# A change to a kernel

A Trainium2 kernel in Tile for eight cores. Each change is traced through the code before it is run; then its result is given, and at the end why.

## The inputs

From the reference program:

~~~python
D_MODEL = 1024
BATCH = 1
SEQ = 128
DEPTH = 1
DEC_BATCH = 1
DEC_SEQ = 128
PAST_LEN = 128
GRID_W = 64
D_MIX = D_MODEL
CONV_CH = D_MIX // 2
RWKV_DIM = D_MIX - CONV_CH
HEAD_DIM = 64
RWKV_HEADS = RWKV_DIM // HEAD_DIM
CONV_WIDTH = 31
DECAY_LORA = 64
ICLR_LORA = 64
GATE_LORA = 128
N_EXPERTS = 32
TOP_K = 4
D_FF = D_MODEL
SWIGLU_LIMIT = 7.0
SWIGLU_ALPHA = 1.702
ROUTE_BLOCK = 128
RMS_EPS = 1e-6
LN_EPS = 1e-5
GN_EPS = 64e-5
N_MOD = 6
IN_COLS = 2 * CONV_CH + 3 * RWKV_DIM
kernel_name = 'hybrid_conv_rwkv7_moe_diffusion_step'
~~~

## The kernel

This version passes the check below. Parts that the changes do not touch are left out, as marked.

~~~python
import numpy as np
import ml_dtypes
import concourse.bass as bass
import concourse.tile as tile
from concourse import mybir
F32 = mybir.dt.float32
BF = mybir.dt.bfloat16
AF = mybir.ActivationFunctionType
OP = mybir.AluOpType
ALL = ("core_a", "core_b", "hbm")
GROUPS = [list(range(8))]
CAP = 96
NPASS = (256 + CAP - 1) // CAP
DECAY = float(np.exp(-0.5))
def input_shard_spec():
    return {
        "state_wkv_fwd": (None, None, ALL, None, None),
        "state_wkv_bwd": (None, None, ALL, None, None),
        "conv_w": (None, None, ALL),
        "conv_b": (None, ALL),
        "rw_w0": (None, None, ALL),
        "rw_w2": (None, None, None, ALL),
# ... lines 23 to 30 left out
        "w_gu": (None, ALL, None, None),
        "b_gu": (None, ALL, None),
        "w_down": (None, ALL, None, None),
        "b_down": (None, ALL, None),
    }
def kernel(tc, ins, outs):
    nc = tc.nc
    V, S, G, T = nc.vector, nc.scalar, nc.gpsimd, nc.tensor
    nc.scalar.preload_act_table_set("natural_log_exp_and_others")
    p = np.arange(128)
    ident = (p[:, None] == p[None, :])
    u_s, u_i = p[:, None] < p[None, :], p[:, None] <= p[None, :]
    l_s, l_i = p[:, None] > p[None, :], p[:, None] >= p[None, :]
    id64 = (p[:, None] % 64) == np.arange(64)[None, :]
    sel0 = (p[:, None] % 16) == np.arange(32)[None, :]
    sel1 = (p[:, None] % 16 + 16) == np.arange(32)[None, :]
    hb = (p[:, None] % 32) == (np.arange(64)[None, :] % 32)
    bo64 = (p[:, None] // 64) == (p[None, :] // 64)
    fwd = (p < 64)
    cols = np.stack([np.where(fwd, 1.0, -1.0), np.where(fwd, 0.0, 1.0), np.where(fwd, -1.0, 0.0)], 1)
    iota = np.broadcast_to(np.arange(128)[None, :], (128, 128))
    parts = [("ident", ident), ("us", u_s), ("ui", u_i), ("ls", l_s), ("li", l_i), ("id64", id64),
             ("sel0", sel0), ("sel1", sel1), ("hb", hb), ("bo64", bo64), ("iota", iota), ("cols", cols)]
    off, blob = {}, []
    o = 0
    for n, a in parts:
        off[n] = (o, o + a.shape[1])
        o += a.shape[1]
        blob.append(a.astype(np.float32))
    ncst = o + (o % 2)
    blob = np.concatenate(blob + [np.zeros((128, ncst - o), np.float32)], 1).astype(ml_dtypes.bfloat16)
    cst_d = nc.inline_tensor(blob, name="cst")
    pid_sp = nc.sync.partition_id()
    pid_v = nc.vector.partition_id()
    pe = tc.sbuf_pool(name="pe", bufs=1)
    P = pe.__enter__()
    gu_t = [P.tile([128, 8, 2048], BF, name=f"gu{e}") for e in range(2)]
    dn_t = [P.tile([128, 8, 1024], BF, name=f"dn{e}") for e in range(2)]
    cst = P.tile([128, ncst], BF, name="cst")
    pay = P.tile([32, 1024], BF, name="pay")
    payg = P.tile([32, 32], BF, name="payg")
    allpay = P.tile([128, 2, 1024], BF, name="allpay")
    allg = P.tile([128, 2, 32], BF, name="allg")
    x1r = P.tile([64, 512], F32, name="x1r")
    ggr = P.tile([64, 512], F32, name="ggr")
    identf = P.tile([128, 128], F32, name="identf")
    onesf = P.tile([128, 128], F32, name="onesf")
    meanf = P.tile([128, 128], F32, name="meanf")
    hbf = P.tile([128, 64], F32, name="hbf")
    bgT = P.tile([128, 64], F32, name="bgT")
    bdn = P.tile([4, 1024], BF, name="bdn")
    epst = P.tile([128, 4], F32, name="epst")
    def C(n):
        return cst[:, off[n][0]:off[n][1]]
# ... lines 85 to 89 left out
    W = tp.__enter__()
    psp = tc.psum_pool(name="psA", bufs=8)
    PS = psp.__enter__()
    cnt = [0]
    def after(a, b, sync=True):
        tc.add_manual_dep(a.ins, b.ins.name, mybir.DependencyInfo(
            mybir.DependencyClass.Sync if sync else mybir.DependencyClass.NoSync, mybir.DependencyReason.DATA), reason="order")
    def ps(shape, dt=F32):
        cnt[0] += 1
        return PS.tile(shape, dt, name=f"ps{cnt[0]}", tag="ps", bufs=6)
    def px(shape, dt=F32):
        cnt[0] += 1
        return PS.tile(shape, dt, name=f"px{cnt[0]}", tag="px", bufs=2)
    def w(name, shape, dt=F32, **k):
        return W.tile(shape, dt, name=name, **k)
    def vec(name, tag):
        return W.tile([128, 256], F32, name=name, tag=tag)
    dma = nc.sync.dma_start
    ada_v = ins["ada_w"][0].rearrange("(k p) n -> p k n", p=128)
    win_v = ins["w_in"][0].rearrange("(k p) (j c) -> p k j c", p=128, j=5)
    wts = P.tile([128, 8, 704], BF, name="wts", tag="g2a")
    lora = wts[:, :, 0:384].rearrange("p k (i n) -> p k i n", i=3)
    wpr = wts[:, :, 384:704].rearrange("p k (i n) -> p k i n", i=5)
    early = P.tile([128, 8192], BF, name="early", tag="g2b")
    xr_t = early[:, 0:2048].rearrange("p (q n) -> p q n", q=2)
    adaA = early[:, 2048:4096].rearrange("p (k n) -> p k n", k=8)
    adaB = early[:, 4096:8192].rearrange("p (k n) -> p k n", k=8)
    crow = w("crow", [16, 128], BF)
    rowsA = w("rowsA", [56, 128], BF)
    R_KK, R_KA, R_W0, R_A0, R_RK, R_CB, R_CW, R_POST, R_FFN, R_PFF, R_LG, R_LB = 0, 1, 2, 3, 4, 5, 6, 37, 45, 53, 61, 69
    NR1, NR2 = 37, 77
    rows = w("rows", [NR2, 128], BF)
    rows2 = w("rows2", [40, 128], BF)
    w2b = w("w2b", [128, 2, 64], BF)
    g2b = w("g2b", [128, 64], BF)
    gnr = w("gnr", [128, 2, 64], BF)
# ... lines 126 to 128 left out
    bgr = w("bgr", [64, 128], BF)
    xo = w("xo", [32, 1024], BF)
    G.memset(rows2[:], 0.0)
    dma(out=crow[0:8, :], in_=ins["c_ctx"].rearrange("(k p) -> k p", p=128))
    dma(out=crow[8:16, :], in_=ins["c"][0].rearrange("(k p) -> k p", p=128))
    dma(out=cst[:], in_=cst_d[:])
    dma(out=adaA, in_=ada_v[:, :, bass.ds(pid_sp * 256, 256)])
    dma(out=rowsA[0:48, :], in_=ins["ada_b"][0].rearrange("(k p) -> k p", p=128))
    dma(out=rowsA[48:56, :], in_=ins["pre_mix_g"][0].rearrange("(k p) -> k p", p=128))
    for q, n in enumerate(("x_prompt", "x_sample")):
        dma(out=xr_t[:, q, :], in_=ins[n][0])
    for d in range(2):
        dma(out=lora[:, :, 0, d * 64:(d + 1) * 64], in_=ins["rw_w1"][0, d].rearrange("(k p) n -> p k n", p=128))
        dma(out=lora[:, :, 1, d * 64:(d + 1) * 64], in_=ins["rw_a1"][0, d].rearrange("(k p) n -> p k n", p=128))
    def wload(sl):
        dma(out=wpr[:, :, sl, :], in_=win_v[:, :, sl, bass.ds(pid_sp * 64, 64)])
    def dup(ap):
        return ap.unsqueeze(1).broadcast_to([ap.shape[0], 2, 64])
    def row2(r, n=1):
        return rows[r:r + n, :].rearrange("r (h c) -> r h c", h=2)
    dma(out=row2(R_KK), in_=dup(ins["rw_k_k"][0:1, :]))
    dma(out=row2(R_KA), in_=dup(ins["rw_k_a"][0:1, :]))
    dma(out=rows[R_W0:R_W0 + 1, :], in_=ins["rw_w0"][0].rearrange("h c -> (h c)").unsqueeze(0))
    dma(out=rows[R_A0:R_A0 + 1, :], in_=ins["rw_a0"][0].rearrange("h c -> (h c)").unsqueeze(0))
    wload(3)
    wload(2)
    dma(out=row2(R_RK), in_=dup(ins["rw_r_k"][0]))
    dma(out=row2(R_CB), in_=dup(ins["conv_b"][0:1, :]))
    dma(out=row2(R_CW, 31), in_=dup(ins["conv_w"][0]))
    dma(out=w2b[:, 0, :], in_=ins["rw_w2"][0].rearrange("h i c -> (h i) c"))
    dma(out=w2b[:, 1, :], in_=ins["rw_a2"][0].rearrange("h i c -> (h i) c"))
# ... lines 160 to 162 left out
    dma(out=lora[:, :, 2, :], in_=ins["rw_g1"][0].rearrange("(k p) n -> p k n", p=128))
    dma(out=s0r[:, 0, :], in_=ins["state_wkv_fwd"][0, 0, 0])
    dma(out=s0r[:, 1, :], in_=ins["state_wkv_bwd"][0, 0, 0])
    dma(out=g2b[:], in_=ins["rw_g2"][0])
    def load_gu(e, t, ks=range(8), k0=0, cols=1024):
        return [dma(out=t[:, k - k0, c:c + cols], in_=ins["w_gu"][0, e, k * 128:(k + 1) * 128, c:c + cols])
                for k in ks for c in range(0, 2048, cols)]
    def load_dn(e, t, cols=1024):
        return [dma(out=t[:, k, c:c + cols], in_=ins["w_down"][0, e, k * 128:(k + 1) * 128, c:c + cols])
                for k in range(8) for c in range(0, 1024, cols)]
    for k in range(0, 8, 2):
        dma(out=adaB[:, k:k + 2], in_=ada_v[:, k:k + 2, bass.ds(pid_sp * 512 + 2048, 512)])
    dma(out=gnr[:, 0, :], in_=ins["rw_gn_g"][0:1, :].partition_broadcast(128))
    dma(out=gnr[:, 1, :], in_=ins["rw_gn_b"][0:1, :].partition_broadcast(128))
    load_gu(0, gu_t[0], range(0, 2))
    dma(out=rows2[24:32, 0:64], in_=ins["conv_ln_g"][0].rearrange("(k p) -> k p", p=64))
    dma(out=rows2[32:40, 0:64], in_=ins["conv_ln_b"][0].rearrange("(k p) -> k p", p=64))
    for r, n in ((0, "post_mix_g"), (8, "pre_ffn_g"), (16, "post_ffn_g")):
        dma(out=rows2[r:r + 8, :], in_=ins[n][0].rearrange("(k p) -> k p", p=128))
    load_gu(0, gu_t[0], range(2, 8))
    dma(out=rtw[:], in_=ins["router_w"][0].rearrange("(k p) n -> p k n", p=128))
    dma(out=rtb[:], in_=ins["router_b"][0:1, :].partition_broadcast(32))
    for q, n in enumerate(("x_prompt", "x_sample")):
        dma(out=xo[q * 16:q * 16 + 16, :], in_=ins[n][0, bass.ds(pid_sp * 16, 16), :])
    V.memset(onesf[:], 1.0)
    V.memset(meanf[:], 1.0 / 1024)
    V.tensor_copy(identf[:], C("ident"))
    pc = ps([128, 16], BF)
    T.transpose(pc[:], crow[:], C("ident")[0:16, 0:16])
    cT = w("cT", [128, 16])
    V.tensor_copy(cT[:], pc[:])
    ce = w("ce", [128, 16])
    S.activation(ce[:], cT[:], AF.Exp, scale=-1.0)
    V.tensor_scalar(ce[:], ce[:], 1.0, None, OP.add)
    V.reciprocal(ce[:], ce[:])
# ... lines 198 to 201 left out
    V.tensor_tensor(cs[:, :, 2:4], cTv, cs[:, :, 0:2], OP.subtract)
    def mods(ada, nj, name):
        pm = px([128, nj, 4])
        for j in range(nj):
            for k in range(8):
                T.matmul(pm[:, j, :], ada[:, k, j * 128:(j + 1) * 128], cs[:, k, :], start=(k == 0), stop=(k == 7))
        mo = w(name, [128, nj, 2])
        t = w(name + "t", [128, nj, 2])
        S.copy(t[:], pm[:, :, 0:2])
        V.tensor_tensor(mo[:], t[:], pm[:, :, 2:4], OP.add)
        return mo
    def gather(dst, src, pattern, stream):
        with tc.collective(replica_groups=GROUPS, shared_outs=[dst], sems=1, stream=stream) as cc:
            (recv,) = cc.sems
            cc.remote_dma_broadcast_einops(dst, src, remote_sem=recv, repeat=pattern)
            cc.wait_inc(recv, 16, acquire=[dst])
    def a2a(dst, src, pattern, stream):
        with tc.collective(replica_groups=GROUPS, shared_outs=[dst], sems=1, stream=stream) as cc:
            (recv,) = cc.sems
            cc.remote_dma_broadcast_einops(dst, src, remote_sem=recv, rearrange=pattern)
            cc.wait_inc(recv, 16, acquire=[dst])
# ... lines 223 to 227 left out
    fvA = w("fvA", [128, 56])
# ... lines 229 to 244 left out
            V.tensor_scalar(dg[:, a, q, :], C("ident"), rsp[:, a, q:q + 1], None, OP.mult)
# ... lines 246 to 268 left out
    fv = w("fv", [128, NR2])
    fvc = V.tensor_copy(fv[:, 0:NR1], prow2[:])
    after(fvc, last_ht, False)
    def col(r):
        return fv[:, r:r + 1]
# ... lines 274 to 282 left out
    g2f = w("g2f", [128, 64])
# ... lines 284 to 302 left out
    cdg = w("cdg", [128, 31, 64], BF)
# ... lines 304 to 307 left out
    G.tensor_copy(hbf[:], C("hb"))
    def proj_multi(lhss):
        pp = [ps([128, 256]) for _ in lhss]
        for k in range(8):
            for a in range(2):
                for i, lhs in enumerate(lhss):
                    T.matmul(pp[i][:], lhs(k), hT[:, a, k, :], start=(k == 0 and a == 0), stop=(k == 7 and a == 1))
        return pp
# ... lines 316 to 327 left out
    T.matmul(p_a[:], w2f[:, 1, :], ta[:], start=True, stop=True)
    def sigmoid(out, in_, nbias, tmp=None):
        t = out if tmp is None else tmp
        if nbias is None:
            S.activation(t, in_, AF.Exp, scale=-1.0)
        else:
            S.activation(t, in_, AF.Exp, scale=-1.0, bias=nbias)
        S.activation(t, t, AF.Ln, bias=1.0)
        S.activation(out, t, AF.Exp, scale=-1.0)
# ... lines 337 to 348 left out
    V.tensor_scalar(kk[:], kf[:], col(R_KK), None, OP.mult)
    kk2 = vec("kk2", "vH")
    V.tensor_tensor(kk2[:], kk[:], kk[:], OP.mult)
    p_kn = ps([128, 256])
    T.matmul(p_kn[:], bo64f[:], kk2[:], start=True, stop=True)
    V.tensor_scalar(kk2[:], p_kn[:], 1e-24, None, OP.max)
    S.activation(kk2[:], kk2[:], AF.Ln)
    S.activation(kk2[:], kk2[:], AF.Exp, scale=-0.5)
    V.tensor_tensor(kk[:], kk[:], kk2[:], OP.mult)
    p_v = ps([128, 2, 64])
    for q in range(2):
        for k in range(8):
            for a in range(2):
                T.matmul(p_v[:, q, :], hT[:, a, k, q * 128:(q + 1) * 128], wpr[:, k, 4, :],
                         start=(k == 0 and a == 0), stop=(k == 7 and a == 1))
    vt = w("vt", [128, 2, 64])
    S.copy(vt[:], p_v[:])
    p_c, p_g = proj_multi([lambda k: wts[:, k, 384:384 + 128], lambda k: lora[:, k, 2, :]])
    pcs = vec("pcs", "vN")
    S.copy(pcs[:], p_c[:])
    sg = vec("sg", "vO")
    S.copy(sg[:], p_g[:])
    cl = vec("cl", "vA")
    ones1 = onesf[:]
    for q in range(2):
        qs = slice(q * 128, (q + 1) * 128)
        V.tensor_tensor_scan(cl[:, qs], ones1, lw[:, qs], 0.0, OP.mult, OP.add)
    tot = cl[:].rearrange("p (q t) -> p q t", q=2)[:, :, 127]
    nht = w("nht", [128, 2])
    V.tensor_scalar(nht[:], tot, -0.5, None, OP.mult)
    eh = w("eh", [128, 2])
    S.activation(eh[:], nht[:], AF.Exp, scale=-1.0)
    Y = vec("Y", "vI")
    for q in range(2):
        qs = slice(q * 128, (q + 1) * 128)
        V.tensor_scalar(Y[:, qs], cl[:, qs], nht[:, q:q + 1], sgn[:, 0:1], OP.add, OP.mult)
    gm = vec("gm", "vH")
    em = vec("em", "vB")
    V.scalar_tensor_tensor(gm[:], lw[:], sgn[:, 1:2], Y[:], OP.mult, OP.add)
    V.scalar_tensor_tensor(em[:], lw[:], sgn[:, 2:3], Y[:], OP.mult, OP.add)
# ... lines 389 to 398 left out
    def q3(t):
        return t[:].rearrange("p (q t) -> p q t", q=2)
    V.scalar_tensor_tensor(ar[:, :, 0, :], q3(kk), -1.0, q3(eE), OP.mult, OP.mult)
    bt = vec("bt", "vL")
    V.tensor_tensor(bt[:], kk[:], av[:], OP.mult)
    V.tensor_tensor(bt[:], bt[:], eN[:], OP.mult)
    kt = vec("kt", "vM")
# ... lines 406 to 410 left out
    for q in range(2):
        T.matmul(p_bc[:, q:q + 1], rkd[:, q * 128:(q + 1) * 128], rkc[:], start=True, stop=True)
    bc = w("bc", [128, 2])
    V.tensor_copy(bc[:], p_bc[:])
    ps0 = ps([128, 64], BF)
    T.transpose(ps0[:], s0r[:].rearrange("i d j -> i (d j)"), C("ident")[0:64, 0:64])
    s0s = w("s0s", [128, 64])
    V.tensor_scalar(s0s[:], ps0[:], eh[:, 1:2], None, OP.mult)
    s0b = w("s0b", [128, 2, 64])
    G.memset(s0b[:], 0.0)
    for h in range(2):
        hs = slice(h * 64, h * 64 + 64)
        G.tensor_copy(s0b[hs, h, :], s0s[hs, :])
    wo = P.tile([128, 8, 1024], BF, name="wo", tag="g2a")
    for i in range(2):
        v = ins["w_out"][0, i * 512:(i + 1) * 512, :].rearrange("(r p) n -> p r n", p=64)
        for r in range(0, 8, 2):
            dma(out=wo[i * 64:(i + 1) * 64, r:r + 2], in_=v[:, r:r + 2])
    dma(out=bgr[:], in_=ins["b_gu"][0].rearrange("e (m p) -> (e m) p", p=128))
    dma(out=bdn[:], in_=ins["b_down"][0])
    load_dn(0, dn_t[0])
    load_gu(1, gu_t[1], cols=512)
    def bR(ap, n=8):
        return ap.unsqueeze(1).broadcast_to([ap.shape[0], n, ap.shape[1]])
    MT = w("MTt", [128, 2, 2, 2, 2, 128], tag="MT")
    slv = w("slvt", [128, 2048], tag="slv")
    TX = slv[:, 0:1024].rearrange("p (q a d x n) -> p q a d x n", q=2, a=2, d=2, x=2)
    PP = slv[:, 1024:1536].rearrange("p (q a d n) -> p q a d n", q=2, a=2, d=2)
    PD = slv[:, 1536:1792].rearrange("p (q d n) -> p q d n", q=2, d=2)
    Z = slv[:, 1792:2048].rearrange("p (q d n) -> p q d n", q=2, d=2)
    hb_ = [slice(0, 64), slice(64, 128)]
    for d in range(2):
        hs = hb_[d]
        pb = ps([128, 2, 2, 128])
        pA = ps([128, 2, 64])
        for q in range(2):
            T.matmul(pb[:, q].rearrange("p a t -> p (a t)"), bt[hs, q * 128:(q + 1) * 128], ar[hs, q].rearrange("p a t -> p (a t)"), start=True, stop=True)
        for q in range(2):
            for h in range(2):
# ... lines 450 to 498 left out
    U = w("U", [128, 2, 2, 64])
    def half(d, src, first):
        h = d if first else 1 - d
        r = hb_[h]
        pu = ps([128, 2, 64])
        for q in range(2):
            T.matmul(pu[r, q], TX[r, q, 0, d, 1, :], src[r, q, d, :], start=True, stop=True)
        if d:
            S.copy(U[r, :, d, :], pu[r])
        else:
            V.tensor_copy(U[r, :, d, :], pu[r])
    for d in range(2):
# ... lines 511 to 513 left out
        pu = ps([128, 2, 64])
        for q in range(2):
            T.matmul(pu[r1, q], MT[r0, d, 0, q, 0, r1], U[r0, q, d, :], start=True, stop=True)
        V.tensor_tensor(Z[r1, :, d, :], Z[r1, :, d, :], pu[r1], OP.add)
    for d in range(2):
        half(d, Z, False)
    sgt = vec("sgt", "vP")
    S.activation(sgt[0:64, :], pcs[64:128, :], AF.Exp, scale=-1.0)
    S.activation(sgt[0:64, :], sgt[0:64, :], AF.Ln, bias=1.0)
    S.activation(sgt[0:64, :], sgt[0:64, :], AF.Exp, scale=-1.0)
    uf = W.tile([64, 256], F32, name="uf", tag="vA")
    G.tensor_tensor(uf[:], pcs[0:64, :], sgt[0:64, :], OP.mult)
    up = w("up", [128, 4, 94], BF)
    G.memset(up[:], 0.0)
    tl = w("tl", [64, 256], BF)
    th = w("th", [64, 256], BF)
    S.copy(th[:], uf[:])
    V.tensor_tensor(tl[:], uf[:], th[:], OP.subtract)
    for src, r in ((th, slice(0, 64)), (tl, slice(64, 128))):
        G.tensor_copy(up[r, 0, 15:94], src[:, 0:79])
        G.tensor_copy(up[r, 1, 0:79], src[:, 49:128])
        G.tensor_copy(up[r, 2:4, 15:79], src[:, 128:256].rearrange("p (s t) -> p s t", s=2))
    p_cv = px([128, 4, 64])
    for tp_ in range(31):
        cs_ = slice((tp_ % 2) * 64, (tp_ % 2) * 64 + 64)
        T.matmul(p_cv[cs_], cdg[:, tp_, :], up[:, :, tp_:tp_ + 64], start=(tp_ < 2), stop=(tp_ >= 29))
    cvs = W.tile([64, 8, 2, 16], F32, name="cvs", tag="vB")
    cvo = W.tile([64, 256], F32, name="cvo", tag="vC")
    S.activation(cvo[:], p_cv[64:128].rearrange("p a b -> p (a b)"), AF.Identity, bias=fv[0:64, R_CB:R_CB + 1])
    def qst(ap):
        return ap.rearrange("p (q s t) -> p s q t", q=2, s=8)
    V.tensor_tensor(cvs[:], qst(p_cv[0:64].rearrange("p a b -> p (a b)")), qst(cvo[:]), OP.add)
    prow3 = px([128, 40], BF)
    T.transpose(prow3[:], rows2[:], C("ident")[0:40, 0:40])
    V.tensor_copy(fv[:, NR1:NR2], prow3[:])
    cve = w("cve", [64, 8, 32])
    a2a(cve[:], cvs[:].rearrange("p s q t -> p (s q t)"), "R p (S t) -> S p R t", "c")
    sigmoid(sg[:], sg[:], None)
    p_gt = px([128, 2, 64])
    for q in range(2):
        T.matmul(p_gt[:, q, :], sg[:, q * 128:(q + 1) * 128], g2f[:], start=True, stop=True)
    gg = w("gg", [128, 2, 64])
    gb = w("gb", [128, 2, 64])
    V.tensor_tensor(gg[:], p_gt[:], gnr[:, 0, :].unsqueeze(1).broadcast_to([128, 2, 64]), OP.mult)
    for q in range(2):
        V.scalar_tensor_tensor(gb[:, q, :], vt[:, q, :], bc[:, q:q + 1], gnr[:, 1, :], OP.mult, OP.add)
    V.tensor_tensor(gb[:], gb[:], p_gt[:], OP.mult)
    mB = mods(adaB, 4, "mB")
    mgr = w("mgr", [128, 8, 8])
    gather(mgr[:], mB[:].rearrange("p j s -> p (j s)"), "R p f -> S p R f", "b")
    mg = w("mg", [128, 4, 8, 2])
    V.tensor_tensor(mg[:].rearrange("p j c s -> p (j c) s"), mgr[:].rearrange("p r (m s) -> p (r m) s", m=4),
                    fvA[:, 16:48].unsqueeze(2).broadcast_to([128, 32, 2]), OP.add)
    def fcol(r):
        return fv[:, r:r + 8].unsqueeze(2).broadcast_to([128, 8, 2])
    gg1 = w("gg1", [128, 8, 2])
    V.tensor_tensor(gg1[:], mg[:, 0], fcol(R_POST), OP.mult)
    gs2 = w("gs2", [128, 8, 2])
    V.scalar_tensor_tensor(gs2[:], mg[:, 2], 1.0, fcol(R_FFN), OP.add, OP.mult)
    gg2 = w("gg2", [128, 8, 2])
    V.tensor_tensor(gg2[:], mg[:, 3], fcol(R_PFF), OP.mult)
    po_pre = w("po_pre", [128, 2, 64])
    p_pre = px([128, 2, 64])
    for q in range(2):
        T.matmul(p_pre[:, q], MT[:, 0, 1, q, 1, :], vt[:, q, :], start=True, stop=False)
        T.matmul(p_pre[:, q], MT[:, 1, 1, q, 1, :], vt[:, q, :], start=False, stop=(q == 0))
        if q == 1:
            T.matmul(p_pre[:, q], ar[:, 1, 1, :], s0s[:], start=False, stop=True)
    S.copy(po_pre[:], p_pre[:])
    p_xo = px([128, 8, 32], BF)
    for c in range(8):
        T.transpose(p_xo[:, c, :], xo[:, c * 128:(c + 1) * 128], C("ident")[0:32, 0:32])
    xoT = W.tile([128, 8, 2, 16], F32, name="xoT", tag="vG")
    V.tensor_copy(xoT[:].rearrange("p c q t -> p c (q t)"), p_xo[:])
    p_bg = px([128, 64], BF)
    T.transpose(p_bg[:], bgr[:], C("ident")[0:64, 0:64])
    V.tensor_copy(bgT[:], p_bg[:])
    p_u = ps([128, 2, 64])
    for q in range(2):
        for d in range(2):
            T.matmul(p_u[:, q], MT[:, d, 0, q, 1, :], U[:, q, d, :], start=(d == 0), stop=(d == 1))
    po = w("po", [128, 2, 64])
    V.tensor_tensor(po[:], p_u[:], po_pre[:], OP.add)
# ... lines 597 to 601 left out
    grs = w("grs", [128, 2])
    S.activation(grs[:], mv[:, :, 1], AF.Ln, bias=epst[:, 2:3])
    S.activation(grs[:], grs[:], AF.Exp, scale=-0.5)
    on = w("on", [128, 2, 64])
    for q in range(2):
# ... lines 607 to 613 left out
    csq = W.tile([64, 8, 32], F32, name="csq", tag="vD")
# ... lines 615 to 639 left out
        src = p_ot[q * 64:(q + 1) * 64, :].rearrange("p (r t) -> p r t", r=8)
        S.copy(mix_in[64:128, 0, :, q * 16:(q + 1) * 16], src)
        V.tensor_tensor(mix_in[64:128, 1, :, q * 16:(q + 1) * 16], src, mix_in[64:128, 0, :, q * 16:(q + 1) * 16], OP.subtract)
    gu2b = P.tile([128, 4, 2048], BF, name="gu2b", tag="g2b")
    load_gu(2, gu2b, range(4, 8), 4, cols=512)
    p_mx = ps([128, 8, 32])
    for m in range(8):
        for r in range(8):
            for a in range(2):
                T.matmul(p_mx[:, m, :], wo[:, r, m * 128:(m + 1) * 128], mix_in[:, a, r, :],
                         start=(r == 0 and a == 0), stop=(r == 7 and a == 1))
    def rms_bcast(src, name):
        sq = w(name + "sq", [128, 8, 32], tag="vA")
        S.activation(sq[:], src, AF.Square)
        s1 = w(name + "s1", [128, 32])
        V.tensor_reduce(s1[:], sq[:].rearrange("p c t -> p t c"), mybir.AxisListType.X, OP.add)
        pq = ps([128, 32])
        T.matmul(pq[:], meanf[:], s1[:], start=True, stop=True)
        rs = w(name + "rs", [128, 32])
        S.activation(rs[:], pq[:], AF.Ln, bias=epst[:, 0:1])
        S.activation(rs[:], rs[:], AF.Exp, scale=-0.5)
        return rs
    def b16(ap):
        return ap.unsqueeze(3).broadcast_to([128, 8, 2, 16])
    def cqt(ap):
        return ap.rearrange("p c (q t) -> p c q t", q=2)
    x1 = W.tile([128, 8, 2, 16], F32, name="x1", tag="vH")
    x1f = x1[:].rearrange("p c q t -> p c (q t)")
# ... lines 668 to 677 left out
    h2p = w("h2p", [128, 8, 32], BF)
    S.copy(h2p[:], h2f)
    p_lg = ps([32, 32])
    for c in range(8):
        T.matmul(p_lg[:], h2f[:, c, :], rtf[:, c, :], start=(c == 0), stop=(c == 7))
    p_ht = ps([32, 8, 128], BF)
    for c in range(8):
        T.transpose(p_ht[:, c, :], h2p[:, c, :], C("ident"))
    S.copy(pay[:, 0:512], p_ht[:, 0:4].rearrange("p c d -> p (c d)"))
    V.tensor_copy(pay[:, 512:1024], p_ht[:, 4:8].rearrange("p c d -> p (c d)"))
    lg = w("lg", [32, 32])
    V.tensor_tensor(lg[:], p_lg[:], rtb[:], OP.add)
    m8 = w("m8", [32, 8])
    V.max(m8[:], lg[:])
    nm = w("nm", [32, 1])
    V.tensor_scalar(nm[:], m8[:, 0:1], -1.0, None, OP.mult)
    ex = w("ex", [32, 32])
    S.activation(ex[:], lg[:], AF.Exp, bias=nm[:])
    gs = w("gs", [32, 1])
    V.scalar_tensor_tensor(ex[:], lg[:], m8[:, 3:4], ex[:], OP.is_ge, OP.mult, accum_out=gs[:])
    V.reciprocal(gs[:], gs[:])
    V.tensor_scalar(payg[:], ex[:], gs[:], None, OP.mult)
    with tc.collective(replica_groups=GROUPS, shared_outs=[allpay[:], allg[:]], sems=2, stream="p") as cc:
        r1, r2 = cc.sems
        for q in range(2):
            cc.remote_dma_broadcast_einops(allpay[:, q, :], pay[q * 16:q * 16 + 16, :], remote_sem=r1, repeat="R t f -> S (R t) f")
        for q in range(2):
            cc.remote_dma_broadcast_einops(allg[:, q, :], payg[q * 16:q * 16 + 16, :], remote_sem=r2, repeat="R t f -> S (R t) f")
        cc.wait_inc(r2, 32, acquire=[allg[:]])
        cc.wait_inc(r1, 32, acquire=[allpay[:]])
    x4 = w("x4", [128, 2, 4, 2, 32], tag="cdg")
    for h in range(2):
        V.tensor_copy(x4[:, 0, :, h, :], x1f[:, h * 4:h * 4 + 4, :])
        G.tensor_copy(x4[:, 1, :, h, :].rearrange("p c (q t) -> p c q t", q=2), gg2[:, h * 4:h * 4 + 4, :].unsqueeze(3).broadcast_to([128, 4, 2, 16]))
    for i, dst in ((0, x1r), (1, ggr)):
        p_x = ps([64, 4, 128])
        for c in range(4):
            T.transpose(p_x[:, c, :], x4[:, i, c].rearrange("p h t -> p (h t)"), identf[:])
        S.copy(dst[:], p_x[:].rearrange("p c d -> p (c d)"))
    fs = w("fs", [128, 2, 128], tag="vE")
    V.tensor_scalar(fs[:, 0, :], bt[:, 0:128], eh[:, 0:1], None, OP.mult)
    V.tensor_scalar(fs[:, 1, :], kt[:, 0:128], eh[:, 0:1], None, OP.mult)
    p_fs = ps([128, 2, 128])
    for i in range(2):
        T.transpose(p_fs[:, i, :], fs[:, i, :], identf[:])
    fst = w("fst", [128, 2, 128], tag="vF")
    S.copy(fst[:], p_fs[:])
    p_sf = ps([64, 2, 64])
    for d in range(2):
        T.matmul(p_sf[:, d, :], U[:, 0, d, :], fst[:, 0, d * 64:(d + 1) * 64], start=True, stop=False)
        T.matmul(p_sf[:, d, :], vt[:, 0, :], fst[:, 1, d * 64:(d + 1) * 64], start=False, stop=True)
    sfo = w("sfo", [64, 128], BF)
    S.copy(sfo[:], p_sf[:].rearrange("p d j -> p (d j)"))
    sfg = P.tile([64, 8, 128], BF, name="sfg")
    gather(sfg[:], sfo[:], "R p f -> S p R f", "s")
    psp.__exit__(None, None, None)
    tp.__exit__(None, None, None)
    xp = tc.sbuf_pool(name="exp", bufs=1, reuse_waits="tile")
    X = xp.__enter__()
    dn_t.append(X.tile([128, 8, 1024], BF, name="dn2"))
    py_p = tc.psum_pool(name="psY", bufs=1)
    PY = py_p.__enter__()
    pw_p = tc.psum_pool(name="psW", bufs=4)
    PW = pw_p.__enter__()
    def pw(shape, dt=F32):
        cnt[0] += 1
        return PW.tile(shape, dt, name=f"pw{cnt[0]}", tag="pw")
    y = [[PY.tile([128, 512], F32, name=f"y{q}{h}") for h in range(2)] for q in range(2)]
    gown = X.tile([128, 2, 4], F32, name="gown")
    gall = allg
    gcp = V.tensor_copy(gown[:], gall[:, :, bass.ds(pid_v * 4, 4)])
    gu2a = P.tile([128, 4, 2048], BF, name="gu2a", tag="g2a")
# ... lines 750 to 752 left out
    sel = X.tile([128, 2, 4], BF, name="sel")
    V.tensor_scalar(sel[:], gown[:], 0.0, None, OP.is_gt)
    selc = X.tile([128, 2, 4], F32, name="selc")
    V.tensor_copy(selc[:], sel[:])
    onesb = X.tile([128, 128], BF, name="onesb")
# ... lines 758 to 764 left out
    rk = X.tile([128, 3, 4], F32, name="rk")
    V.tensor_copy(rk[:], p_rk2[:])
    def select(j, Pt, e, val):
        for q in range(2):
            r = rk[:, q, e]
            if j:
                rt = X.tile([128, 1], F32, name=f"rt{j}", tag="rt", bufs=2)
                V.tensor_scalar(rt[:], r, float(j * CAP), None, OP.subtract)
                r = rt[:]
            V.tensor_scalar(Pt[:, q, :], C("iota")[:, 0:CAP], r, val[:, q, e], OP.is_equal, OP.mult)
    def gather_tokens(Pt, xge):
        for hh in range(2):
            pg = pw([128, 4, CAP])
            for c in range(4):
                cc_ = (hh * 4 + c) * 128
                for q in range(2):
                    T.matmul(pg[:, c, :], allpay[:, q, cc_:cc_ + 128], Pt[:, q, :], start=(q == 0), stop=(q == 1))
            if hh:
                V.tensor_copy(xge[:, 4:8, :], pg[:])
            else:
                S.copy(xge[:, 0:4, :], pg[:])
    def scatter_mat(Pt, pgte):
        p_pt = pw([CAP, 2, 128], BF)
        for q in range(2):
            T.transpose(p_pt[:, q, :], Pt[:, q, :], C("ident"))
        S.copy(pgte, p_pt[:])
    sig = []
    def expert(gu, dn, xge, Pt, pgte, bias, last, nm, nxt=None):
        act = X.tile([128, 8, CAP], BF, name=f"act{nm}", tag="act", bufs=2)
        for hf in range(2):
            pgl = [pw([128, 4, CAP]) for _ in range(2)]
            for gl in range(2):
                for mi in range(4):
                    m = gl * 8 + hf * 4 + mi
                    for k in range(8):
                        T.matmul(pgl[gl][:, mi, :], gu(k, m), xge[:, k, :], start=(k == 0), stop=(k == 7))
            g = X.tile([128, 4, CAP], BF, name=f"g{nm}{hf}", tag="g", bufs=2)
            l = X.tile([128, 4, CAP], BF, name=f"l{nm}{hf}", tag="l", bufs=2)
            sgm = X.tile([128, 4, CAP], BF, name=f"sgm{nm}{hf}", tag="sgm", bufs=2)
            V.tensor_tensor(g[:], pgl[0][:], bias(0, hf), OP.add)
            V.tensor_scalar(g[:], g[:], 7.0, None, OP.min)
            sig.append(S.activation(sgm[:], g[:], AF.Sigmoid, scale=1.702))
            V.tensor_tensor(l[:], pgl[1][:], bias(1, hf), OP.add)
            V.tensor_scalar(l[:], l[:], 7.0, -7.0, OP.min, OP.max)
            V.scalar_tensor_tensor(l[:], l[:], 1.0, g[:], OP.add, OP.mult)
            V.tensor_tensor(act[:, hf * 4:hf * 4 + 4, :], l[:], sgm[:], OP.mult)
        if nxt is not None:
            gather_tokens(Pm[:, nxt], xg[:, nxt])
        scatter_mat(Pt, pgte)
        oe = X.tile([CAP, 1024], BF, name=f"oe{nm}", tag="oe", bufs=2)
        for h in range(2):
            pd = pw([CAP, 512])
            for k in range(8):
                T.matmul(pd[:], act[:, k, :], dn[:, k, h * 512:(h + 1) * 512], start=(k == 0), stop=(k == 7))
            if h:
                V.tensor_copy(oe[:, 512:1024], pd[:])
            else:
                S.copy(oe[:, 0:512], pd[:])
        for h in range(2):
            for q in range(2):
                T.matmul(y[q][h][:], pgte[:, q, :], oe[:, h * 512:(h + 1) * 512], start=False, stop=last)
    def slab(t):
        return lambda k, m: t[:, k, m * 128:(m + 1) * 128]
    gu_f = [slab(gu_t[0]), slab(gu_t[1]),
            lambda k, m: (gu2a if k < 4 else gu2b)[:, k % 4, m * 128:(m + 1) * 128], slab(gu_t[0])]
    dn_t.append(dn_t[0])
    Pm = X.tile([128, 4, 2, CAP], BF, name="Pm")
    Pg = X.tile([128, 4, 2, CAP], BF, name="Pg")
    xg = X.tile([128, 4, 8, CAP], BF, name="xg", tag="xg")
    pgt = X.tile([CAP, 4, 2, 128], BF, name="pgt")
    def one(t):
        return t.rearrange("p q (e o) -> p q e o", o=1)
    for e in range(4):
        select(0, Pm[:, e], slice(e, e + 1), selc)
    for e in range(4):
        select(0, Pg[:, e], slice(e, e + 1), gown)
    def bias_of(bt_, e0):
        def f(gl, hf):
            c0 = e0 + gl * 8 + hf * 4
            return bt_[:, c0:c0 + 4].unsqueeze(2).broadcast_to([128, 4, CAP])
        return f
    gather_tokens(Pm[:, 0], xg[:, 0])
    gob = X.tile([128, 2, 4], BF, name="gob")
    V.tensor_copy(gob[:], gown[:])
    p_go = pw([4, 2, 128], BF)
    for q in range(2):
        T.transpose(p_go[:, q, :], gob[:, q, :], C("ident"))
    goT = X.tile([4, 2, 128], BF, name="goT")
    S.copy(goT[:], p_go[:])
    for q in range(2):
        for h in range(2):
            T.matmul(y[q][h][:], goT[:, q, :], bdn[:, h * 512:(h + 1) * 512], start=True, stop=False)
    for e in range(4):
        if e == 3:
            load_gu(3, gu_t[0])
            load_dn(3, dn_t[0])
        expert(gu_f[e], dn_t[e], xg[:, e], Pg[:, e], pgt[:, e], bias_of(bgT, e * 16), e == 3, f"{e}", e + 1 if e < 3 else None)
    after(S.preload_act_table_set("natural_log_exp_and_others"), sig[-1], False)
    sel32 = X.tile([128, 2, 32], BF, name="sel32")
    V.tensor_scalar(sel32[:], allg[:], 0.0, None, OP.is_gt)
    p_cn = pw([128, 32])
    for q in range(2):
        T.matmul(p_cn[:], onesb[:], sel32[:, q, :], start=(q == 0), stop=(q == 1))
    ovs = X.tile([128, 1], F32, name="ovs")
    V.tensor_reduce(ovs[:], p_cn[:], mybir.AxisListType.X, OP.max)
    V.tensor_scalar(ovs[:], ovs[:], float(CAP), 0.0, OP.subtract, OP.max)
    ovi = X.tile([128, 1], mybir.dt.int32, name="ovi")
    V.tensor_copy(ovi[:], ovs[:])
    def combine(nm):
        yb = X.tile([128, 2, 1024], BF, name="yb" + nm, tag="yb")
        yr = X.tile([128, 2, 1024], BF, name="yr" + nm, tag="yr")
        for h in range(2):
            V.tensor_copy(yb[:, h, 0:512], y[0][h][:])
            S.copy(yb[:, h, 512:1024], y[1][h][:])
            a2a(yr[:, h, :], yb[:, h, :], "R (S t) f -> S (R t) f", f"y{h}" + nm)
        p_y = pw([64, 512])
        for h in range(2):
            for q in range(2):
                T.matmul(p_y[h * 32:h * 32 + 32, :], C(f"sel{q}"), yr[:, h, q * 512:(q + 1) * 512], start=(q == 0), stop=(q == 1))
        ysq = X.tile([64, 512], BF, name="ysq" + nm, tag="ysq")
        sy = X.tile([64, 1], F32, name="sy" + nm, tag="sy")
        S.activation(ysq[:], p_y[:], AF.Square, accum_out=sy[:])
        fo = X.tile([64, 512], F32, name="fo" + nm, tag="fo")
        V.tensor_tensor(fo[:], p_y[:], ggr[:], OP.mult)
        p_sy = pw([64, 1])
        T.matmul(p_sy[:], hbf[0:64, :], sy[:], start=True, stop=True)
        S.activation(sy[:], p_sy[:], AF.Ln, scale=1.0 / 1024, bias=epst[0:64, 0:1])
        S.activation(sy[:], sy[:], AF.Exp, scale=-0.5)
        fob = X.tile([64, 512], BF, name="fob" + nm, tag="fob")
        V.scalar_tensor_tensor(fob[:], fo[:], sy[:], x1r[:], OP.mult, OP.add)
        fg = X.tile([64, 8, 512], BF, name="fg" + nm, tag="xg")
        gather(fg[:], fob[:], "R p f -> S p R f", "f" + nm)
        for h in range(2):
            for q in range(2):
                eng = nc.sync if q else nc.scalar
                g0 = h * 32 + q * 16
                eng.dma_start(out=outs[q][0].rearrange("(r t) d -> t r d", t=16)[:, :, h * 512:(h + 1) * 512], in_=fg[g0:g0 + 16, :, :])
    combine("")
    for d in range(2):
        dma(out=outs[2 + d][0, 0].rearrange("h i j -> i h j"), in_=sfg[:, :, d * 64:(d + 1) * 64])
    nov = nc.values_load(ovi[0:1, 0:1], min_val=0, max_val=1024)
    with tc.If(nov > 0):
        xg2 = X.tile([128, 8, CAP], BF, name="xg2")
        pgt2 = X.tile([CAP, 2, 128], BF, name="pgt2")
        Pm2 = X.tile([128, 2, CAP], BF, name="Pm2")
        bg2 = X.tile([128, 16], F32, name="bg2")
        with tc.For_i(0, 4) as ei:
            gsl = ins["w_gu"][0, bass.ds(ei, 1)].rearrange("e (k p) n -> p (e k) n", p=128)
            dsl = ins["w_down"][0, bass.ds(ei, 1)].rearrange("e (k p) n -> p (e k) n", p=128)
            for k in range(8):
                dma(out=gu_t[0][:, k, :], in_=gsl[:, k, :])
                dma(out=dn_t[0][:, k, :], in_=dsl[:, k, :])
            V.tensor_copy(bg2[:], bgT[:, bass.ds(ei * 16, 16)])
            for j in range(1, NPASS):
# ... lines 919 to 926 left out
~~~

## The check

Each version is built for the chip and then run in the instruction-level simulator with its race detector on. The run must end, and the outputs must be finite and agree with the reference within bounds. A version can fail by a data race, a semaphore race, a deadlock, NaN or inf, wrong values, a read of memory that it has not written, or a refusal by the build. The simulator fills memory that was never written with NaN and refuses most reads of bytes that still belong to an earlier tile. Tile gives a tile its slot at its first write; tiles of one tag take their slots in the order in which the code first writes them, while other ready work may be reordered; a deadlock over slots is found when the kernel is built.

## Change 1, to the kernel above

~~~diff
--- before.py
+++ after.py
@@ -44,7 +44,7 @@
     id64 = (p[:, None] % 64) == np.arange(64)[None, :]
     sel0 = (p[:, None] % 16) == np.arange(32)[None, :]
     sel1 = (p[:, None] % 16 + 16) == np.arange(32)[None, :]
-    hb = (p[:, None] % 32) == (np.arange(64)[None, :] % 32)
+    hb = ((p[:, None] // 32) == (np.arange(64)[None, :] // 32)) & ((p[:, None] % 16) == (np.arange(64)[None, :] % 16))
     bo64 = (p[:, None] // 64) == (p[None, :] // 64)
     fwd = (p < 64)
     cols = np.stack([np.where(fwd, 1.0, -1.0), np.where(fwd, 0.0, 1.0), np.where(fwd, -1.0, 0.0)], 1)
@@ -363,11 +363,33 @@
                          start=(k == 0 and a == 0), stop=(k == 7 and a == 1))
     vt = w("vt", [128, 2, 64])
     S.copy(vt[:], p_v[:])
-    p_c, p_g = proj_multi([lambda k: wts[:, k, 384:384 + 128], lambda k: lora[:, k, 2, :]])
-    pcs = vec("pcs", "vN")
-    S.copy(pcs[:], p_c[:])
-    sg = vec("sg", "vO")
-    S.copy(sg[:], p_g[:])
+    (p_c,) = proj_multi([lambda k: wts[:, k, 384:384 + 128]])
+    (p_g,) = proj_multi([lambda k: lora[:, k, 2, :]])
+    mB = mods(adaB, 4, "mB")
+    mgr = w("mgr", [128, 8, 8])
+    gather(mgr[:], mB[:].rearrange("p j s -> p (j s)"), "R p f -> S p R f", "b")
+    p_xo = px([128, 8, 32], BF)
+    for c in range(8):
+        T.transpose(p_xo[:, c, :], xo[:, c * 128:(c + 1) * 128], C("ident")[0:32, 0:32])
+    xoT = W.tile([128, 8, 2, 16], F32, name="xoT", tag="vG")
+    V.tensor_copy(xoT[:].rearrange("p c q t -> p c (q t)"), p_xo[:])
+    p_bg = px([128, 64], BF)
+    T.transpose(p_bg[:], bgr[:], C("ident")[0:64, 0:64])
+    V.tensor_copy(bgT[:], p_bg[:])
+    prow3 = px([128, 40], BF)
+    T.transpose(prow3[:], rows2[:], C("ident")[0:40, 0:40])
+    V.tensor_copy(fv[:, NR1:NR2], prow3[:])
+    mg = w("mg", [128, 4, 8, 2])
+    V.tensor_tensor(mg[:].rearrange("p j c s -> p (j c) s"), mgr[:].rearrange("p r (m s) -> p (r m) s", m=4),
+                    fvA[:, 16:48].unsqueeze(2).broadcast_to([128, 32, 2]), OP.add)
+    def fcol(r):
+        return fv[:, r:r + 8].unsqueeze(2).broadcast_to([128, 8, 2])
+    gg1 = w("gg1", [128, 8, 2])
+    V.tensor_tensor(gg1[:], mg[:, 0], fcol(R_POST), OP.mult)
+    gs2 = w("gs2", [128, 8, 2])
+    V.scalar_tensor_tensor(gs2[:], mg[:, 2], 1.0, fcol(R_FFN), OP.add, OP.mult)
+    gg2 = w("gg2", [128, 8, 2])
+    V.tensor_tensor(gg2[:], mg[:, 3], fcol(R_PFF), OP.mult)
     cl = vec("cl", "vA")
     ones1 = onesf[:]
     for q in range(2):
@@ -517,22 +539,31 @@
         V.tensor_tensor(Z[r1, :, d, :], Z[r1, :, d, :], pu[r1], OP.add)
     for d in range(2):
         half(d, Z, False)
-    sgt = vec("sgt", "vP")
-    S.activation(sgt[0:64, :], pcs[64:128, :], AF.Exp, scale=-1.0)
-    S.activation(sgt[0:64, :], sgt[0:64, :], AF.Ln, bias=1.0)
-    S.activation(sgt[0:64, :], sgt[0:64, :], AF.Exp, scale=-1.0)
-    uf = W.tile([64, 256], F32, name="uf", tag="vA")
-    G.tensor_tensor(uf[:], pcs[0:64, :], sgt[0:64, :], OP.mult)
+    pcs = W.tile([64, 256], F32, name="pcs", tag="vN")
+    S.copy(pcs[:], p_c[0:64, :])
+    sgt = W.tile([64, 256], F32, name="sgt", tag="vP")
+    sigmoid(sgt[:], p_c[64:128, :], None, sgt[:])
+    uf = W.tile([64, 256], F32, name="uf", tag="vO")
+    G.tensor_tensor(uf[:], pcs[:], sgt[:], OP.mult)
     up = w("up", [128, 4, 94], BF)
     G.memset(up[:], 0.0)
-    tl = w("tl", [64, 256], BF)
-    th = w("th", [64, 256], BF)
-    S.copy(th[:], uf[:])
-    V.tensor_tensor(tl[:], uf[:], th[:], OP.subtract)
-    for src, r in ((th, slice(0, 64)), (tl, slice(64, 128))):
-        G.tensor_copy(up[r, 0, 15:94], src[:, 0:79])
-        G.tensor_copy(up[r, 1, 0:79], src[:, 49:128])
-        G.tensor_copy(up[r, 2:4, 15:79], src[:, 128:256].rearrange("p (s t) -> p s t", s=2))
+    def parts(r):
+        return ((up[r, 0, 15:94], uf[:, 0:79]), (up[r, 1, 0:79], uf[:, 49:128]),
+                (up[r, 2:4, 15:79], uf[:, 128:256].rearrange("p (s t) -> p s t", s=2)))
+    for (hi, u), (lo, _) in zip(parts(slice(0, 64)), parts(slice(64, 128))):
+        S.copy(hi, u)
+        G.tensor_tensor(lo, u, hi, OP.subtract)
+    sg = vec("sg", "vQ")
+    sigmoid(sg[:], p_g[:], None)
+    p_gt = px([128, 2, 64])
+    for q in range(2):
+        T.matmul(p_gt[:, q, :], sg[:, q * 128:(q + 1) * 128], g2f[:], start=True, stop=True)
+    gg = w("gg", [128, 2, 64])
+    gb = w("gb", [128, 2, 64])
+    V.tensor_tensor(gg[:], p_gt[:], gnr[:, 0, :].unsqueeze(1).broadcast_to([128, 2, 64]), OP.mult)
+    for q in range(2):
+        V.scalar_tensor_tensor(gb[:, q, :], vt[:, q, :], bc[:, q:q + 1], gnr[:, 1, :], OP.mult, OP.add)
+    V.tensor_tensor(gb[:], gb[:], p_gt[:], OP.mult)
     p_cv = px([128, 4, 64])
     for tp_ in range(31):
         cs_ = slice((tp_ % 2) * 64, (tp_ % 2) * 64 + 64)
@@ -543,35 +574,8 @@
     def qst(ap):
         return ap.rearrange("p (q s t) -> p s q t", q=2, s=8)
     V.tensor_tensor(cvs[:], qst(p_cv[0:64].rearrange("p a b -> p (a b)")), qst(cvo[:]), OP.add)
-    prow3 = px([128, 40], BF)
-    T.transpose(prow3[:], rows2[:], C("ident")[0:40, 0:40])
-    V.tensor_copy(fv[:, NR1:NR2], prow3[:])
     cve = w("cve", [64, 8, 32])
     a2a(cve[:], cvs[:].rearrange("p s q t -> p (s q t)"), "R p (S t) -> S p R t", "c")
-    sigmoid(sg[:], sg[:], None)
-    p_gt = px([128, 2, 64])
-    for q in range(2):
-        T.matmul(p_gt[:, q, :], sg[:, q * 128:(q + 1) * 128], g2f[:], start=True, stop=True)
-    gg = w("gg", [128, 2, 64])
-    gb = w("gb", [128, 2, 64])
-    V.tensor_tensor(gg[:], p_gt[:], gnr[:, 0, :].unsqueeze(1).broadcast_to([128, 2, 64]), OP.mult)
-    for q in range(2):
-        V.scalar_tensor_tensor(gb[:, q, :], vt[:, q, :], bc[:, q:q + 1], gnr[:, 1, :], OP.mult, OP.add)
-    V.tensor_tensor(gb[:], gb[:], p_gt[:], OP.mult)
-    mB = mods(adaB, 4, "mB")
-    mgr = w("mgr", [128, 8, 8])
-    gather(mgr[:], mB[:].rearrange("p j s -> p (j s)"), "R p f -> S p R f", "b")
-    mg = w("mg", [128, 4, 8, 2])
-    V.tensor_tensor(mg[:].rearrange("p j c s -> p (j c) s"), mgr[:].rearrange("p r (m s) -> p (r m) s", m=4),
-                    fvA[:, 16:48].unsqueeze(2).broadcast_to([128, 32, 2]), OP.add)
-    def fcol(r):
-        return fv[:, r:r + 8].unsqueeze(2).broadcast_to([128, 8, 2])
-    gg1 = w("gg1", [128, 8, 2])
-    V.tensor_tensor(gg1[:], mg[:, 0], fcol(R_POST), OP.mult)
-    gs2 = w("gs2", [128, 8, 2])
-    V.scalar_tensor_tensor(gs2[:], mg[:, 2], 1.0, fcol(R_FFN), OP.add, OP.mult)
-    gg2 = w("gg2", [128, 8, 2])
-    V.tensor_tensor(gg2[:], mg[:, 3], fcol(R_PFF), OP.mult)
     po_pre = w("po_pre", [128, 2, 64])
     p_pre = px([128, 2, 64])
     for q in range(2):
@@ -580,14 +584,6 @@
         if q == 1:
             T.matmul(p_pre[:, q], ar[:, 1, 1, :], s0s[:], start=False, stop=True)
     S.copy(po_pre[:], p_pre[:])
-    p_xo = px([128, 8, 32], BF)
-    for c in range(8):
-        T.transpose(p_xo[:, c, :], xo[:, c * 128:(c + 1) * 128], C("ident")[0:32, 0:32])
-    xoT = W.tile([128, 8, 2, 16], F32, name="xoT", tag="vG")
-    V.tensor_copy(xoT[:].rearrange("p c q t -> p c (q t)"), p_xo[:])
-    p_bg = px([128, 64], BF)
-    T.transpose(p_bg[:], bgr[:], C("ident")[0:64, 0:64])
-    V.tensor_copy(bgT[:], p_bg[:])
     p_u = ps([128, 2, 64])
     for q in range(2):
         for d in range(2):
@@ -692,7 +688,8 @@
     nm = w("nm", [32, 1])
     V.tensor_scalar(nm[:], m8[:, 0:1], -1.0, None, OP.mult)
     ex = w("ex", [32, 32])
-    S.activation(ex[:], lg[:], AF.Exp, bias=nm[:])
+    last_exp = S.activation(ex[:], lg[:], AF.Exp, bias=nm[:])
+    after(S.preload_act_table_set("sigmoid_and_others"), last_exp, False)
     gs = w("gs", [32, 1])
     V.scalar_tensor_tensor(ex[:], lg[:], m8[:, 3:4], ex[:], OP.is_ge, OP.mult, accum_out=gs[:])
     V.reciprocal(gs[:], gs[:])
@@ -705,18 +702,18 @@
             cc.remote_dma_broadcast_einops(allg[:, q, :], payg[q * 16:q * 16 + 16, :], remote_sem=r2, repeat="R t f -> S (R t) f")
         cc.wait_inc(r2, 32, acquire=[allg[:]])
         cc.wait_inc(r1, 32, acquire=[allpay[:]])
-    x4 = w("x4", [128, 2, 4, 2, 32], tag="cdg")
+    x4 = w("x4", [128, 2, 4, 2, 2, 16], tag="cdg")
     for h in range(2):
-        V.tensor_copy(x4[:, 0, :, h, :], x1f[:, h * 4:h * 4 + 4, :])
-        G.tensor_copy(x4[:, 1, :, h, :].rearrange("p c (q t) -> p c q t", q=2), gg2[:, h * 4:h * 4 + 4, :].unsqueeze(3).broadcast_to([128, 4, 2, 16]))
+        V.tensor_copy(x4[:, 0, :, :, h, :], x1[:, h * 4:h * 4 + 4])
+        G.tensor_copy(x4[:, 1, :, :, h, :], gg2[:, h * 4:h * 4 + 4, :].unsqueeze(3).broadcast_to([128, 4, 2, 16]))
     for i, dst in ((0, x1r), (1, ggr)):
         p_x = ps([64, 4, 128])
         for c in range(4):
-            T.transpose(p_x[:, c, :], x4[:, i, c].rearrange("p h t -> p (h t)"), identf[:])
+            T.transpose(p_x[:, c, :], x4[:, i, c].rearrange("p q h t -> p (q h t)"), identf[:])
         S.copy(dst[:], p_x[:].rearrange("p c d -> p (c d)"))
     fs = w("fs", [128, 2, 128], tag="vE")
-    V.tensor_scalar(fs[:, 0, :], bt[:, 0:128], eh[:, 0:1], None, OP.mult)
-    V.tensor_scalar(fs[:, 1, :], kt[:, 0:128], eh[:, 0:1], None, OP.mult)
+    G.tensor_scalar(fs[:, 0, :], bt[:, 0:128], eh[:, 0:1], None, OP.mult)
+    G.tensor_scalar(fs[:, 1, :], kt[:, 0:128], eh[:, 0:1], None, OP.mult)
     p_fs = ps([128, 2, 128])
     for i in range(2):
         T.transpose(p_fs[:, i, :], fs[:, i, :], identf[:])
@@ -789,7 +786,7 @@
             T.transpose(p_pt[:, q, :], Pt[:, q, :], C("ident"))
         S.copy(pgte, p_pt[:])
     sig = []
-    def expert(gu, dn, xge, Pt, pgte, bias, last, nm, nxt=None):
+    def expert(gu, dn, xge, Pt, pgte, bias, last, nm, mid=None):
         act = X.tile([128, 8, CAP], BF, name=f"act{nm}", tag="act", bufs=2)
         for hf in range(2):
             pgl = [pw([128, 4, CAP]) for _ in range(2)]
@@ -808,8 +805,8 @@
             V.tensor_scalar(l[:], l[:], 7.0, -7.0, OP.min, OP.max)
             V.scalar_tensor_tensor(l[:], l[:], 1.0, g[:], OP.add, OP.mult)
             V.tensor_tensor(act[:, hf * 4:hf * 4 + 4, :], l[:], sgm[:], OP.mult)
-        if nxt is not None:
-            gather_tokens(Pm[:, nxt], xg[:, nxt])
+        if mid is not None:
+            mid()
         scatter_mat(Pt, pgte)
         oe = X.tile([CAP, 1024], BF, name=f"oe{nm}", tag="oe", bufs=2)
         for h in range(2):
@@ -834,31 +831,34 @@
     pgt = X.tile([CAP, 4, 2, 128], BF, name="pgt")
     def one(t):
         return t.rearrange("p q (e o) -> p q e o", o=1)
-    for e in range(4):
-        select(0, Pm[:, e], slice(e, e + 1), selc)
-    for e in range(4):
-        select(0, Pg[:, e], slice(e, e + 1), gown)
     def bias_of(bt_, e0):
         def f(gl, hf):
             c0 = e0 + gl * 8 + hf * 4
             return bt_[:, c0:c0 + 4].unsqueeze(2).broadcast_to([128, 4, CAP])
         return f
+    select(0, Pm[:, 0], slice(0, 1), selc)
     gather_tokens(Pm[:, 0], xg[:, 0])
-    gob = X.tile([128, 2, 4], BF, name="gob")
-    V.tensor_copy(gob[:], gown[:])
-    p_go = pw([4, 2, 128], BF)
-    for q in range(2):
-        T.transpose(p_go[:, q, :], gob[:, q, :], C("ident"))
-    goT = X.tile([4, 2, 128], BF, name="goT")
-    S.copy(goT[:], p_go[:])
-    for q in range(2):
-        for h in range(2):
-            T.matmul(y[q][h][:], goT[:, q, :], bdn[:, h * 512:(h + 1) * 512], start=True, stop=False)
+    def between(e):
+        if e < 3:
+            select(0, Pm[:, e + 1], slice(e + 1, e + 2), selc)
+            gather_tokens(Pm[:, e + 1], xg[:, e + 1])
+        select(0, Pg[:, e], slice(e, e + 1), gown)
+        if e == 0:
+            gob = X.tile([128, 2, 4], BF, name="gob")
+            V.tensor_copy(gob[:], gown[:])
+            p_go = pw([4, 2, 128], BF)
+            for q in range(2):
+                T.transpose(p_go[:, q, :], gob[:, q, :], C("ident"))
+            goT = X.tile([4, 2, 128], BF, name="goT")
+            S.copy(goT[:], p_go[:])
+            for q in range(2):
+                for h in range(2):
+                    T.matmul(y[q][h][:], goT[:, q, :], bdn[:, h * 512:(h + 1) * 512], start=True, stop=False)
     for e in range(4):
         if e == 3:
             load_gu(3, gu_t[0])
             load_dn(3, dn_t[0])
-        expert(gu_f[e], dn_t[e], xg[:, e], Pg[:, e], pgt[:, e], bias_of(bgT, e * 16), e == 3, f"{e}", e + 1 if e < 3 else None)
+        expert(gu_f[e], dn_t[e], xg[:, e], Pg[:, e], pgt[:, e], bias_of(bgT, e * 16), e == 3, f"{e}", lambda: between(e))
     after(S.preload_act_table_set("natural_log_exp_and_others"), sig[-1], False)
     sel32 = X.tile([128, 2, 32], BF, name="sel32")
     V.tensor_scalar(sel32[:], allg[:], 0.0, None, OP.is_gt)
@@ -880,7 +880,7 @@
         p_y = pw([64, 512])
         for h in range(2):
             for q in range(2):
-                T.matmul(p_y[h * 32:h * 32 + 32, :], C(f"sel{q}"), yr[:, h, q * 512:(q + 1) * 512], start=(q == 0), stop=(q == 1))
+                T.matmul(p_y[q * 32:q * 32 + 32, :], C(f"sel{h}"), yr[:, h, q * 512:(q + 1) * 512], start=(h == 0), stop=(h == 1))
         ysq = X.tile([64, 512], BF, name="ysq" + nm, tag="ysq")
         sy = X.tile([64, 1], F32, name="sy" + nm, tag="sy")
         S.activation(ysq[:], p_y[:], AF.Square, accum_out=sy[:])
@@ -894,10 +894,10 @@
         V.scalar_tensor_tensor(fob[:], fo[:], sy[:], x1r[:], OP.mult, OP.add)
         fg = X.tile([64, 8, 512], BF, name="fg" + nm, tag="xg")
         gather(fg[:], fob[:], "R p f -> S p R f", "f" + nm)
-        for h in range(2):
-            for q in range(2):
-                eng = nc.sync if q else nc.scalar
-                g0 = h * 32 + q * 16
+        for q in range(2):
+            eng = nc.sync if q else nc.scalar
+            for h in range(2):
+                g0 = q * 32 + h * 16
                 eng.dma_start(out=outs[q][0].rearrange("(r t) d -> t r d", t=16)[:, :, h * 512:(h + 1) * 512], in_=fg[g0:g0 + 16, :, :])
     combine("")
     for d in range(2):
~~~

### Trace

1. The diff, in its order.
 - `hb`: new 0/1 mask of the same 64 columns; it feeds `hbf`.
 - Projection hunk: `p_c` and `p_g` (PSUM tag "ps") lose their early copies. The `mB` gather, `p_xo`/`xoT`, `p_bg`/`bgT`, `prow3`/`fv`, `mg`, `gg1`, `gs2` and `gg2` move up here.
 - Convolution hunk: `pcs`, `sgt`, `uf` and `sg` get new shapes or tags (vN, vP, vO, vQ). `up` is filled by ScalarE and GpSimd. The gate part moves ahead of `p_cv`.
 - The old copies of the moved blocks are removed.
 - A preload of "sigmoid_and_others" follows `last_exp`.
 - `x4` goes from (h, qt) to (q, h, t); `fs` moves to GpSimd.
 - `expert` takes `mid`; `between(e)` holds the selects, the gathers and the `y` start matmuls.
 - `combine`: `p_y` rows, `sel` index, output order and `g0`.

2. `hb`. A column c now matches p when p//32 == c//32 and p%16 == c%16. For c=0 over partitions 0..63 that is p=0 and p=16; for c=40 it is p=40 and p=56. The use is `T.matmul(p_sy[:], hbf[0:64, :], sy[:], ...)`. The new row order must therefore be q*32 + h*16 + t, so that the sum joins the two halves h. Steps 3 and 4 test that.

3. `combine`. `yb[:, h, 0:512]` comes from `y[0][h]` and the upper 512 from `y[1][h]`, so `yr[:, h, q*512:...]` is (h, q). `sel0` maps p%16 to rows 0..15 and `sel1` maps it to rows 16..31. Writing with `sel{h}` into `p_y[q*32:q*32+32]` puts t at q*32 + h*16 + t.
 Order of issue: (h0,q0) start, (h0,q1) start, (h1,q0), (h1,q1). Do the starts wipe each other? The Trainium skill's PSUM page gives the zero region as one bank times the written 32-partition quadrants. Here q0 is quadrant 0 and q1 is quadrant 1, so the groups are independent.
 The output reads `g0 = q*32 + h*16` for `outs[q]`, columns h*512, which agrees.

4. `x4`. `x4[:, 0, :, :, h, :]` is [128,4,2,16], and `x1[:, h*4:h*4+4]` is [128,4,2,16]. The transpose operand "p (q h t)" is 64 contiguous columns, giving rows q*32 + h*16 + t. This matches steps 2 and 3, and `ggr` follows the same layout.

5. Moved blocks: who writes each source before its read?
 - `adaB`: `dma(out=adaB[:, k:k + 2], ...)` in the load section, long before. Its bytes in `early` are reused by `gu2b` only after the wkv part. Closed.
 - `cs`: finished before `mods` is defined. Closed.
 - `xo`: `dma(out=xo[q * 16:q * 16 + 16, :], ...)` for q=0 and 1, 32 rows, ahead of `V.memset(onesf[:], 1.0)`. Closed.
 - `rows2`: `G.memset(rows2[:], 0.0)`, then DMAs to rows 0..23 and 24..39, all in the load section. Closed.
 - `fvA`: created above as `fvA = w("fvA", [128, 56])`; its writer lies in left-out lines and its old reader was also later. Nothing to decide here.
 - `bgr`: taken in the next step.

6. `bgr`. The moved read is `T.transpose(p_bg[:], bgr[:], C("ident")[0:64, 0:64])`, now after the `p_g` projection and before `cl = vec("cl", "vA")`. Which line fills `bgr`? The printed writer is `dma(out=bgr[:], in_=ins["b_gu"][0].rearrange("e (m p) -> (e m) p", p=128))`. It stands after the `wo` tile and its loads, which come after `s0b`, after `bc`, and after the whole `cl`/`Y`/`gm` part. The diff does not touch that line.
 In the old code the transpose stood after `xoT`, far below this DMA, so it read loaded data. In the new code the order is transpose first, DMA second.

7. Can Tile repair that order? It derives read-after-write, write-after-read and write-after-write edges from the access history in program order. At the transpose there is no printed earlier write of `bgr`, so no read-after-write edge exists. When the DMA comes, the pair is recorded as write-after-read, so the DMA is held until the transpose has read. Even a lucky reordering cannot supply the data.

8. Could an unseen line write `bgr` earlier? Lines 126 to 128 lie before `bgr = w("bgr", [64, 128], BF)` and so before the tile exists. Other gaps, such as 160 to 162, cannot be read. The one printed writer covers the full 64 rows and would make an earlier load pointless. The passing code never needed one.
 So the 64 x 128 bf16 elements are read before any write. `bgT`, the gate/up bias of all four experts, would come from them.

9. Kind of failure. The check fills unwritten memory with NaN and names a read of memory never written as its own failure. `bgr` also has no slot from a first write at the time of the read, because Tile gives the slot at the first write. Either the read is refused or NaN passes through the transpose into `p_bg`. The root event is the unwritten read, on every schedule.

10. PSUM slots. `p_c` and `p_g` now hold "ps" slots until `S.copy(pcs[:], p_c[0:64, :])`, the `sgt` activation and `sigmoid(sg[:], p_g[:], None)`. That leaves 4 of 6 slots for the wkv loop. Printed live needs such as `pb` and `pA` (two per d) fit in four, but lines 450 to 498 are left out, so the peak is not shown. These readers depend only on the projections and their SBUF tags, so no cycle is visible in the printed lines.

11. Convolution. `S.copy(hi, u)` writes bf16 from `uf`, and `G.tensor_tensor(lo, u, hi, OP.subtract)` writes partitions 64..127 from SBUF inputs on 0..63. Three pieces per half cover 15..93, 0..78 and 15..78, as before. GpSimd has no PSUM operand: `pcs`, `sgt` and `uf` are SBUF. ScalarE may read `p_c[64:128]` in PSUM. `gb` reads `vt`, `bc`, `gnr` and `p_gt`, all written earlier.
 The new name `parts` rebinds the list used at the top, which is already consumed.

12. Experts. `lambda: between(e)` is called inside the same trip, so e is current. For e=0, `between` selects Pm[1], gathers xg[1], selects Pg[0] and issues the four `start=True` matmuls, all before `scatter_mat` and the `start=False` ones. For e=1, Pm[2] and Pg[1] are written before use. For e=3 only Pg[3] is. The `y` banks are thus begun before accumulation.
 The preload follows `last_exp` on ScalarE by a NoSync edge; later loads affect time.

13. Weighing. The layout change (steps 2 to 4) and the expert reordering are consistent. The moved `bgr` transpose is certain on every schedule and comes early in the kernel, before any slot pressure from step 10. The forecast is a failure by reading `bgr` before its DMA. NaN as the reported symptom is the nearest alternative; a build complaint about a tile without a slot, or a slot cycle, is less likely.

Verdict before the run: it reads memory that it has not written, or goes out of bounds (chance of passing: 4 in 100).

### Result

The version produced NaN or inf.

~~~text
concourse.bass_interp.WorkerFailure: Worker process crashed during simulation: 6 (exit code 1)
Worker 6 raised bass_rust.NonfiniteError: px20_582 has 8192 nan elements, 100%
~~~

## Trying a fix

Step 6 found this fault. Worker 6's px20_582 is a "px" tile with 8192 NaN elements, 100%; 128 x 64 = 8192 fits p_bg, whereas p_xo has 32768 and prow3 5120. The bgr load must precede the moved transpose, so it joins the early loads.

~~~diff
--- before.py
+++ after.py
@@ -185,4 +185,5 @@
     for q, n in enumerate(("x_prompt", "x_sample")):
         dma(out=xo[q * 16:q * 16 + 16, :], in_=ins[n][0, bass.ds(pid_sp * 16, 16), :])
+    dma(out=bgr[:], in_=ins["b_gu"][0].rearrange("e (m p) -> (e m) p", p=128))
     V.memset(onesf[:], 1.0)
     V.memset(meanf[:], 1.0 / 1024)
@@ -449,5 +450,4 @@
         for r in range(0, 8, 2):
             dma(out=wo[i * 64:(i + 1) * 64, r:r + 2], in_=v[:, r:r + 2])
-    dma(out=bgr[:], in_=ins["b_gu"][0].rearrange("e (m p) -> (e m) p", p=128))
     dma(out=bdn[:], in_=ins["b_down"][0])
     load_dn(0, dn_t[0])
~~~

The load now fills all 64 rows of bgr before the transpose, which gains a read-after-write dependence on it. The tile already exists there, and no byte count changes. The failing version was built, so slot cycles are unlikely. The other moved printed reads have earlier writers. What remains is a race or wrong values from the new layout, the earlier collective or the reordered experts, hidden until now by the NaN. Chance of passing: 85 in 100.

The patched version passed the check.

The run confirms that the patched version passes in the simulator; it was not run on a chip. The patch cures the fault and keeps every part of the change. It gives up only the load's late place in the sync queue. Loading `bgr` elsewhere above the moved block, or moving `p_bg` and its copy below the old load, would also do. "The other moved printed reads have earlier writers" guessed at left-out lines for `fvA`.

## Why change 1 failed

Tile takes its data dependencies from code order: of the writes to its tile, a read waits only for those that stand above it, and a load below it can only be held behind the read. That rule comes from Tile's tracking of accesses; the NaN comes from the check's stated fill of unwritten memory. Before the change the `bgr` DMA stood above the transpose, and that position gave the transpose a dependence on it.

On a chip (not run) the printed code does harm: `bgT` is copied from the early transpose and serves as bias for four experts. It would hold whatever SBUF contained, because the true `b_gu` arrives only afterwards.

The trace in hindsight. The forecast was right about the cause. The reported symptom is NaN, which step 13 ranked only as "the nearest alternative". Step 6 decided it, by placing the `bgr` DMA after the moved transpose; step 7 showed that Tile cannot supply the order.

Step 9 left open whether the read would be refused, on the ground that `bgr` "has no slot from a first write". The version built and its run reached a computed px tile, so the read was not refused.

The patched version keeps the new layout, the held `p_c` and `p_g` slots and `between`, so the slot question of step 10 and the checks in steps 2 to 5, 11 and 12 are settled for the simulator. Steps 5 (`fvA`), 8 and 10 rested partly on left-out lines.

To carry over. When a block is moved earlier, find the writes that fill each tile it reads, whether by a DMA or by an engine, and check that they still precede the read in code order, as the `bgr` DMA here did not.
